# A change to a kernel

A Trainium2 kernel in Tile for eight cores. Each change is traced through the code before it is run; then its result is given, and at the end why.

## The inputs

From the reference program:

~~~python
D_MODEL = 1024
BATCH = 1
SEQ = 512
DEPTH = 2
N_HEADS = 4
HEAD_DIM = D_MODEL // N_HEADS
BLOCK = 128
D_FF = 2816
N_EXPERTS = 8
TOP_K = 2
D_FF_EXPERT = D_FF // 4
PLE_DIM = 256
N_A = DEPTH // 2
N_B = DEPTH - N_A
N_DENSE = (DEPTH + 1) // 2
N_MOE = DEPTH // 2
DEEPNORM_ALPHA = (2.0 * DEPTH) ** 0.25
DEEPNORM_BETA = (8.0 * DEPTH) ** -0.25
FORGET_BIAS_INIT = 2.0
LN_EPS = 1e-5
kernel_name = "yoco_stickbreak_fox_moe_deepnorm"
_drawn_inputs = setup_float32
def setup_float32(seed: int = 0) -> dict:
    key = jax.random.key(0)
    ks = jax.random.split(key, 20)
    d = D_MODEL
    f32 = jnp.float32
    sd = d ** -0.5
    beta = DEEPNORM_BETA
    nrm = lambda k, shape: jax.random.normal(k, shape, f32)
    x = nrm(ks[0], (BATCH, SEQ, d))
    p = nrm(ks[1], (DEPTH, BATCH, SEQ, PLE_DIM))
    qkv_col_scale = jnp.concatenate([jnp.ones((2 * d,), f32), jnp.full((d,), beta, f32)])
    a_w_qkv = nrm(ks[2], (N_A, d, 3 * d)) * sd * qkv_col_scale
    a_w_o = nrm(ks[3], (N_A, d, d)) * sd * beta
    kvf_col_scale = jnp.concatenate([jnp.ones((d,), f32), jnp.full((d,), beta, f32),
                                     jnp.ones((N_HEADS,), f32)])
    kvf_w = nrm(ks[4], (d, 2 * d + N_HEADS)) * sd * kvf_col_scale
    kvf_b_f = FORGET_BIAS_INIT + 0.1 * nrm(ks[5], (N_HEADS,))
    b_w_q = nrm(ks[6], (N_B, d, d)) * sd
    b_w_o = nrm(ks[7], (N_B, d, d)) * sd * beta
    ffn_w_gu = nrm(ks[8], (N_DENSE, d, 2 * D_FF)) * sd
    ffn_w_down = nrm(ks[9], (N_DENSE, D_FF, d)) * (D_FF ** -0.5) * beta
    moe_w_router = nrm(ks[10], (N_MOE, d, N_EXPERTS)) * sd
    moe_w_gu = nrm(ks[11], (N_MOE, N_EXPERTS, d, 2 * D_FF_EXPERT)) * sd
    moe_w_down = nrm(ks[12], (N_MOE, N_EXPERTS, D_FF_EXPERT, d)) * (D_FF_EXPERT ** -0.5) * beta
    ple_w_proj = nrm(ks[13], (DEPTH, PLE_DIM, d)) * (PLE_DIM ** -0.5) * beta
    ple_w_gate = nrm(ks[14], (DEPTH, d, d)) * sd
    ln_g = 1.0 + 0.02 * nrm(ks[15], (DEPTH, 2, d))
    ln_b = 0.02 * nrm(ks[16], (DEPTH, 2, d))
    return {"x": x, "p": p, "a_w_qkv": a_w_qkv, "a_w_o": a_w_o,
            "kvf_w": kvf_w, "kvf_b_f": kvf_b_f, "b_w_q": b_w_q, "b_w_o": b_w_o,
            "ffn_w_gu": ffn_w_gu, "ffn_w_down": ffn_w_down,
            "moe_w_router": moe_w_router, "moe_w_gu": moe_w_gu, "moe_w_down": moe_w_down,
            "ple_w_proj": ple_w_proj, "ple_w_gate": ple_w_gate,
            "ln_g": ln_g, "ln_b": ln_b}
def setup_float32(seed=0):
    import zlib
    import numpy as np
    out = dict(_drawn_inputs(seed))
    spreads = {}
    factors = {'kvf_b_f': 64.0}
    for name, (base, spread) in spreads.items():
        noise = np.random.default_rng([zlib.crc32(name.encode()), seed]).standard_normal(out[name].shape)
        drawn = base * np.exp(spread * noise) if base else spread * noise
        out[name] = jnp.asarray(drawn.astype(out[name].dtype))
    for name, factor in factors.items():
        out[name] = (out[name] * factor).astype(out[name].dtype)
    return out
def setup_inputs():
    return {k: jnp.asarray(v).astype(jnp.bfloat16) for k, v in setup_float32(0).items()}
~~~

## The kernel

This version passes the check below. Lines that stand in the diff are not repeated here, as marked.

~~~python
import numpy as np
import ml_dtypes
import concourse.bass as bass
from concourse import mybir
BF = mybir.dt.bfloat16
F32 = mybir.dt.float32
ACT = mybir.ActivationFunctionType
ALU = mybir.AluOpType
AX = mybir.AxisListType
PSUM = bass.MemoryType.PSUM
G8 = [list(range(8))]
ALPHA = float((2.0 * 2) ** 0.25)
EPS = 1e-5
SCALE = 1.0 / 16.0
NEG = -1.0e30
ALL8 = ("core_a", "core_b", "hbm")
def input_shard_spec():
    return {
        "p": (None, None, ALL8, None),
        "ffn_w_down": (None, ALL8, None),
        "moe_w_gu": (None, ALL8, None, None),
# ... lines 22 to 28 stand in the diff
    c[:, 256:384] = 1.0
# ... lines 30 to 35 stand in the diff
    for core in range(8):
        p = core % 2
        q = np.arange(64)
        tok = 64 * (q // 32) + 32 * p + q % 32
        out[core, :, 0:64] = (np.arange(128)[:, None] < tok[None, :])
        q = np.arange(128)
        tok = 64 * (q // 32) + 32 * p + q % 32
        out[core, :, 64:320] = np.where(np.arange(256)[None, :] <= tok[:, None], 0.0, NEG)
    return out.reshape(8 * 128, -1).astype(ml_dtypes.bfloat16)
def kernel(tc, ins, outs):
    nc = tc.nc
    out = outs[0]
    x = ins["x"][0]
    V, S, P, T = nc.vector, nc.scalar, nc.gpsimd, nc.tensor
    c_static = nc.inline_tensor(_static_consts(), "c_static")
    c_core = nc.inline_tensor(_core_consts(), "c_core")
    pid_s = nc.sync.partition_id()
    pid_v = nc.vector.partition_id()
    h_s = pid_s // 2
    p_v = pid_v % 2
    ctx = []
    LNEXP = "natural_log_exp_and_others"
    def order(a, b, cls=mybir.DependencyClass.NoSync):
        tc.add_manual_dep(a.ins, b.ins.name, mybir.DependencyInfo(cls, mybir.DependencyReason.DATA), reason="order")
        return a
    def gate_on(dmas, b):
        for d in dmas:
            order(d, b, mybir.DependencyClass.Sync)
    def pool(name, bufs=1, **kw):
        cm = tc.tile_pool(name=name, bufs=bufs, **kw)
        ctx.append(cm)
        return cm.__enter__()
    const = pool("const")
    wts = pool("wts")
    act = pool("act")
    tmp = pool("tmp", bufs=2)
    ex = pool("ex")
    ps = pool("ps", bufs=8, space=PSUM)
# ... lines 74 to 84 stand in the diff
    def load(name, shape, src, tag=None):
        t = wts.tile(shape, BF, name=name, tag=tag or name)
        nc.sync.dma_start(out=t[:], in_=src)
        return t
    wqkv = ins["a_w_qkv"][0].rearrange("(k q) n -> q k n", q=128)
# ... lines 90 to 95 stand in the diff
    maskB = cc_t[:, 64:320]
    lnp = const.tile([64, 128], BF, name="lnp")
# ... lines 98 to 106 stand in the diff
        return nc.sync.dma_start(out=out_, in_=in_)
    def load8(t, src, n=2):
        v = src.rearrange("(k q) n -> q k n", q=128)
        w = 8 // n
        return [dma(t[:, i * w:(i + 1) * w], v[:, i * w:(i + 1) * w]) for i in range(n)]
    wo_a = wts.tile([128, 8, 1024], BF, name="wo_a", tag="wo")
    load8(wo_a, ins["a_w_o"][0])
    wgu = wts.tile([128, 2, 8, 352], BF, name="wgu")
    gsrc = ins["ffn_w_gu"][0].rearrange("(k q) n -> q k n", q=128)
    for j in range(2):
        dma(wgu[:, j], gsrc[:, :, bass.ds(pid_s * 352 + 2816 * j, 352)])
    wdn = wts.tile([128, 3, 1024], BF, name="wdn")
    dsrc = ins["ffn_w_down"][0]
    dma(wdn[:, 0:2], dsrc[0:256].rearrange("(k q) n -> q k n", q=128))
    dma(wdn[0:96, 2], dsrc[256:352])
    wproj = {}
    def load_proj(i):
# ... lines 124 to 167 stand in the diff
            for k in range(2):
                T.matmul(b[:, m * 64:(m + 1) * 64], lhsT=wproj[l][:, k, m * 128:(m + 1) * 128], rhs=pT[:, l, k, :],
                         start=(k == 0), stop=(k == 1))
        t = act.tile([128, 512], F32, name=f"proj{l}")
        V.tensor_copy(t[:], b[:])
        return t
    OFF = [0, 256, 448, 576, 640]
    def proj_T(wt, rhs_of_k, n, dst, nm):
        for m in range(2):
            b = bank(nm)
            for k in range(8):
                T.matmul(b[:, 0:n], lhsT=wt[:, k, m * 128:(m + 1) * 128], rhs=rhs_of_k(k), start=(k == 0), stop=(k == 7))
            (V.tensor_copy if m == 0 else S.copy)(dst[:, m, :], b[:, 0:n])
# ... lines 181 to 187 stand in the diff
    zb = [bank("z0"), bank("z1")]
    zslot = [zb[0][:, 0:256], zb[0][:, 256:448], zb[1][:, 0:128], zb[1][:, 128:192]]
    for kb in range(4):
        for m in range(2):
            T.matmul(zslot[kb], lhsT=kT[:, m, kb * 128:(kb + 1) * 128], rhs=qT[:, m, kb * 64:256], start=(m == 0), stop=(m == 1))
    S.preload_act_table(ACT.Softplus)
    for b, lo, hi in ((zb[0], 0, 448), (zb[1], 448, 640)):
        n = hi - lo
        last = S.activation(spf[:, lo:hi], b[:, 0:n], ACT.Softplus, scale=SCALE)
        V.scalar_tensor_tensor(ls[:, lo:hi], b[:, 0:n], SCALE, spf[:, lo:hi], op0=ALU.mult, op1=ALU.subtract)
        P.tensor_copy(spb[:, lo:hi], spf[:, lo:hi])
    order(S.preload_act_table_set(LNEXP), last)
    for kb in range(4):
        V.tensor_tensor(spb[:, OFF[kb]:OFF[kb] + 64], spf[:, OFF[kb]:OFF[kb] + 64], maskA, op=ALU.mult)
    v_sb = act.tile([128, 4, 256], BF, name="v_sb", tag="v_sb")
    for c in range(4):
        b = bank("vp")
        for k in range(8):
            T.matmul(b[:, 0:256], lhsT=xT[:, k, c * 128:(c + 1) * 128], rhs=wa[2][:, k, :], start=(k == 0), stop=(k == 7))
        (V.tensor_copy if c % 2 == 0 else S.copy)(v_sb[:, c, :], b[:, 0:256])
    tb = [bank("t0"), bank("t1")]
    tslot = [tb[0][:, 0:256], tb[0][:, 256:448], tb[1][:, 0:128], tb[1][:, 128:192]]
    for kb in range(4):
        T.matmul(tslot[kb], lhsT=tri_tail, rhs=spb[:, OFF[kb]:OFF[kb + 1]], start=True, stop=(kb == 3))
        for j in range(kb + 1, 4):
            n = 256 - 64 * j
            T.matmul(tslot[kb][:, (j - kb) * 64:(j - kb) * 64 + n], lhsT=ones, rhs=spb[:, OFF[j]:OFF[j + 1]],
                     start=False, stop=(j == 3))
    aT = act.tile([128, 640], BF, name="aT")
    for b, lo, hi in ((tb[0], 0, 448), (tb[1], 448, 640)):
        V.tensor_tensor(ls[:, lo:hi], ls[:, lo:hi], b[:, 0:hi - lo], op=ALU.subtract)
        S.activation(aT[:, lo:hi], ls[:, lo:hi], ACT.Exp)
    for kb in range(4):
        V.tensor_tensor(aT[:, OFF[kb]:OFF[kb] + 64], aT[:, OFF[kb]:OFF[kb] + 64], maskA, op=ALU.mult)
    def attn_out(lhs, rhs_of, dst, nm):
        osend = act.tile([128, 8, 64], BF, name=nm)
        for m in range(2):
            b = bank("o")
            for kb in range(4):
                T.matmul(b[:, kb * 64:256], lhsT=lhs[:, kb, m * 128:(m + 1) * 128], rhs=rhs_of(kb),
                         start=(kb == 0), stop=(kb == 3))
# ... lines 229 to 284 stand in the diff
            w = min(128, ff - c * 128)
            bg, bu = bank("g"), bank("u")
            for k in range(8):
                i = T.matmul(bg[0:w, :], lhsT=gslice(k, c * 128, w), rhs=rview(src, k), start=(k == 0), stop=(k == 7))
            for k in range(8):
                T.matmul(bu[0:w, :], lhsT=uslice(k, c * 128, w), rhs=rview(src, k), start=(k == 0), stop=(k == 7))
            if c == 0:
                first_mm[0] = i
# ... lines 293 to 300 stand in the diff
            for m4 in range(4):
                m = half * 4 + m4
                b = bank("y")
                for c in range(nch):
                    w = min(128, ff - c * 128)
                    T.matmul(b[:, :], lhsT=wd[0:w, c, m * 128:(m + 1) * 128], rhs=hT[0:w, c], start=(c == 0), stop=(c == nch - 1))
                (V.tensor_copy if m % 2 == 0 else S.copy)(ys[:, :, m4 * 64:(m4 + 1) * 64],
# ... lines 308 to 321 stand in the diff
    wbv = wts.tile([128, 8, 257], BF, name="wbv", tag="wqkv2")
    wbq = wts.tile([128, 8, 256], BF, name="wbq", tag="wqkv0")
    bf_bc = const.tile([128, 1], BF, name="bf_bc")
    wrt = const.tile([128, 8, 8], BF, name="wrt")
    wo_b = wts.tile([128, 8, 1024], BF, name="wo_b", tag="wo")
    with nc.allow_non_contiguous_dma(reason="forget column"):
        gate_on([dma(wbv[:, :, 0:256], kvs[:, :, bass.ds(h_s * 256 + 1024, 256)]),
                 dma(wbv[:, :, 256:257], kvs[:, :, bass.ds(h_s + 2048, 1)]),
                 dma(wb[:], kvs[:, :, bass.ds(h_s * 256, 256)]),
                 dma(wbq[:], ins["b_w_q"][0].rearrange("(k q) n -> q k n", q=128)[:, :, bass.ds(h_s * 256, 256)]),
                 dma(bf_bc[:], ins["kvf_b_f"][None, bass.ds(h_s, 1)].to_broadcast([128, 1])),
# ... lines 333 to 374 stand in the diff
            wpg_b = wts.tile([128, 8, 1024], BF, name="wpg_b", tag="wpg")
            wmdn = wts.tile([128, 6, 1024], BF, name="wmdn")
            msrc = ins["moe_w_down"][0, 0]
            gate_on([dma(wmdn[:, 0:5], msrc[0:640].rearrange("(k q) n -> q k n", q=128)),
                     dma(wmdn[0:64, 5], msrc[640:704]),
                     *load8(wpg_b, ins["ple_w_gate"][1])], i)
        (V.tensor_copy if c % 2 == 0 else S.copy)(v2[:, c, :], b[:, 0:256])
    bff = const.tile([128, 1], F32, name="bff")
    V.tensor_copy(bff[:], bf_bc[:])
    V.tensor_scalar(ft[:], ft[:], bff[:, 0:1], None, op0=ALU.add)
    fa = act.tile([128, 4], F32, name="fa")
    S.activation(fa[:], ft[:], ACT.Abs)
    S.activation(fa[:], fa[:], ACT.Exp, scale=-1.0)
    S.activation(fa[:], fa[:], ACT.Ln, bias=1.0)
    fm = act.tile([128, 4], F32, name="fm")
    V.tensor_scalar(fm[:], ft[:], -1.0, 0.0, op0=ALU.mult, op1=ALU.max)
    V.tensor_tensor(fm[:], fm[:], fa[:], op=ALU.add)
    V.tensor_scalar(fm[:], fm[:], 16.0, None, op0=ALU.mult)
    lhi = act.tile([128, 4], BF, name="lhi")
    lhf = act.tile([128, 4], F32, name="lhf")
    llo = act.tile([128, 4], BF, name="llo")
    V.tensor_copy(lhi[:], fm[:])
    V.tensor_copy(lhf[:], lhi[:])
    V.tensor_tensor(llo[:], fm[:], lhf[:], op=ALU.subtract)
    lbc = act.tile([128, 4, 2, 128], BF, name="lbc", tag="lbc")
# ... lines 400 to 408 stand in the diff
    PT = act.tile([128, 640], BF, name="PT")
    for j in range(2):
        n = 256 * (j + 1)
        b = bank("zB")
        for m in range(2):
            T.matmul(b[:, 0:n], lhsT=qT2[:, m, j * 128:(j + 1) * 128], rhs=kT2[:, m, 0:n], start=(m == 0), stop=False)
        for c in range(2 * (j + 1)):
            for hl in range(2):
                T.matmul(b[:, c * 128:n], lhsT=lbc[:, c, hl, :], rhs=U[:, 0:n - c * 128], start=False, stop=False)
        T.matmul(b[:, n - 256:n], lhsT=ident, rhs=maskB, start=False, stop=True)
        mx = tmp.tile([128, 1], F32, name="mx", tag="mx")
        V.tensor_reduce(mx[:], b[:, 0:n], axis=AX.X, op=ALU.max)
        V.tensor_scalar(mx[:], mx[:], -SCALE, None, op0=ALU.mult)
        pe = act.tile([128, 512], F32, name="pe", tag="psg")
        sm = tmp.tile([128, 1], F32, name="sm", tag="sm")
        S.activation(pe[:, 0:n], b[:, 0:n], ACT.Exp, scale=SCALE, bias=mx[:, 0:1], accum_out=sm[:])
        V.reciprocal(sm[:], sm[:])
        pb = tmp.tile([128, 512], BF, name="pb", tag="pb")
        V.tensor_scalar(pb[:, 0:n], pe[:, 0:n], sm[:, 0:1], None, op0=ALU.mult)
        tpb = bank("ptp", BF)
        for kb in range(2 * (j + 1)):
            T.transpose(tpb[:, kb * 128:(kb + 1) * 128], pb[:, kb * 128:(kb + 1) * 128], ident)
        for kb in range(2 * (j + 1)):
            q0 = max(64 * kb, 128 * j)
            w = 128 * (j + 1) - q0
# ... lines 434 to 450 stand in the diff
    sel = act.tile([64, 8], BF, name="sel")
    V.tensor_scalar(sel[:], lg[:], srt[:, 1:2], None, op0=ALU.is_ge)
    b = bank("pos")
    T.matmul(b[0:64, 0:8], lhsT=sc[0:64, 384:448], rhs=sel[:], start=True, stop=True)
    T.matmul(b[:, 8:16], lhsT=ones[0:64, :], rhs=sel[:], start=True, stop=True)
    posm = act.tile([64, 8], F32, name="posm")
    V.tensor_tensor(posm[:], b[0:64, 0:8], sel[:], op=ALU.mult)
    slot = act.tile([64, 4, 8, 16], BF, name="slot", tag="kT")
    def slots(c):
# ... lines 460 to 466 stand in the diff
            for k in range(2):
                T.matmul(b[:, k * 256:(k + 1) * 256], lhsT=x3tok[:, (k2 * 2 + k) * 128:(k2 * 2 + k + 1) * 128],
                         rhs=slot[:, 2 * h:2 * h + 2].rearrange("t c e s -> t e c s"), start=True, stop=True)
            (V.tensor_copy if k2 % 2 == 0 else S.copy)(
                xsend[h][:, :, k2 * 64:(k2 + 1) * 64].rearrange("q e (k s) -> q e k s", s=32),
                b[:, :].rearrange("q (k e s) -> q e k s", k=2, e=8))
        a2a(xd[h], xsend[h])
    slots(0)
    slots(1)
    dispatch(0)
    V.tensor_copy(xsend[1][:, :, 256:264], b[:, 8:16].unsqueeze(2).to_broadcast([128, 8, 8]))
# ... lines 478 to 483 stand in the diff
    S.activation(num[:], num[:], ACT.Exp)
    den = act.tile([64, 1], F32, name="den")
    V.tensor_scalar(den[:], num[:, 8:9], 1.0, None, op0=ALU.add)
    V.reciprocal(den[:], den[:])
    gt = act.tile([64, 8], BF, name="gt")
    V.tensor_scalar(gt[:], num[:, 0:8], den[:, 0:1], None, op0=ALU.mult)
    gslot = act.tile([64, 4, 128], BF, name="gslot", tag="qT")
    V.tensor_tensor(gslot[:].rearrange("t c (e s) -> t c e s", s=16), slot[:],
# ... lines 492 to 498 stand in the diff
    yret = [yA_r[i // 2][:].rearrange("q r f -> q (r f)")[:, (i % 2) * 1024:(i % 2) * 1024 + 1024] for i in range(4)]
    ysend = [tmp.tile([128, 2, 1024], BF, name=f"ysend{h}", tag="ys") for h in range(2)]
    def expert_h(h):
        for c in range(6):
            w = min(128, 704 - c * 128)
            bg, bu = bank("g"), bank("u")
            for bb, o in ((bg, 0), (bu, 704)):
                for k in range(8):
                    T.matmul(bb[0:w, 0:256], lhsT=wmgu[:, k, o + c * 128:o + c * 128 + w],
                             rhs=xd[h][:, :, k * 32:(k + 1) * 32].rearrange("q r (c s) -> q c r s", s=16),
                             start=(k == 0), stop=(k == 7))
            sg = tmp.tile([128, 256], BF, name="sg", tag="sg")
            last = S.activation(sg[0:w], bg[0:w, 0:256], ACT.Silu)
            V.tensor_tensor(hB[0:w, h, c], bu[0:w, 0:256], sg[0:w], op=ALU.mult)
        return last
    def expert_y(h, send):
        for c2 in range(2):
            for n in range(2):
                b = bank("y")
                for c in range(6):
                    w = min(128, 704 - c * 128)
                    T.matmul(b[:, :], lhsT=hB[0:w, h, c, c2 * 128:(c2 + 1) * 128], rhs=wmdn[0:w, c, n * 512:(n + 1) * 512],
                             start=(c == 0), stop=(c == 5))
                (V.tensor_copy if n == 0 else S.copy)(ysend[h][:, c2, n * 512:(n + 1) * 512], b[:, :])
            if send:
# ... lines 524 to 530 stand in the diff
    ET = mybir.EngineType
    fv = nc.values_load(flag[:], engines=(ET.PE, ET.Activation, ET.DVE), min_val=0, max_val=64)
    with tc.If(fv > 32):
        expert_h(1)
        expert_y(1, False)
    S.preload_act_table_set(LNEXP)
# ... lines 537 to 560 stand in the diff
~~~

## The check

Each version is built for the chip and then run in the instruction-level simulator with its race detector on. The run must end, and the outputs must be finite and agree with the reference within bounds. A version can fail by a data race, a semaphore race, a deadlock, NaN or inf, wrong values, a read of memory that it has not written, or a refusal by the build. The simulator fills memory that was never written with NaN and refuses most reads of bytes that still belong to an earlier tile. Tile gives a tile its slot at its first write; tiles of one tag take their slots in the order in which the code first writes them, while other ready work may be reordered; a deadlock over slots is found when the kernel is built.

## Change 1, to the kernel above

~~~diff
--- before.py
+++ after.py
@@ -22,7 +22,7 @@
         "moe_w_down": (None, ALL8, None, None),
     }
 def _static_consts():
-    c = np.zeros((128, 128 * 5 + 64), np.float32)
+    c = np.zeros((128, 128 * 6 + 64), np.float32)
     i = np.arange(128)
     c[:, 0:128] = np.eye(128)
     c[:, 128:256] = (i[:, None] > i[None, :])
@@ -30,6 +30,7 @@
     c[:, 384:512] = (i[:, None] <= i[None, :])
     c[:, 512:640] = 1.0
     c[:, 640:704] = np.arange(1, 65)[None, :]
+    c[:, 704:832] = 1.0 / 1024.0
     return c.astype(ml_dtypes.bfloat16)
 def _core_consts():
     out = np.zeros((8, 128, 64 + 256), np.float32)
@@ -74,11 +75,13 @@
     def bank(name="bank", dt=F32):
         n = 512 if dt == F32 else 1024
         return ps.tile([128, n], dt, name=name, tag="bank")
-    sc = const.tile([128, 704], BF, name="sc")
-    nc.sync.dma_start(out=sc[:], in_=c_static[:, :])
-    ident = sc[:, 0:128]
+    sc = const.tile([128, 832], BF, name="sc")
+    ident_t = const.tile([128, 128], BF, name="ident_t")
+    nc.sync.dma_start(out=ident_t[:], in_=c_static[:, 0:128])
+    ident = ident_t[:, :]
     tri_tail = sc[:, 128:256]
     ones = sc[:, 256:384]
+    ones_avg = sc[:, 704:832]
     x_sb = act.tile([128, 4, 1024], BF, name="x_sb", tag="big8")
     for c in range(4):
         nc.sync.dma_start(out=x_sb[:, c, :], in_=x[c * 128:(c + 1) * 128, :])
@@ -90,6 +93,7 @@
     wa = [wts.tile([128, 8, 256], BF, name=f"wa{j}", tag=f"wqkv{j}") for j in range(3)]
     for j in (1, 0, 2):
         nc.sync.dma_start(out=wa[j][:], in_=wqkv[:, :, bass.ds(h_s * 256 + 1024 * j, 256)])
+    nc.sync.dma_start(out=sc[:], in_=c_static[:, :])
     cc_t = const.tile([128, 320], BF, name="cc_t")
     nc.sync.dma_start(out=cc_t[:], in_=c_core[bass.ds(pid_s * 128, 128), :])
     maskA = cc_t[:, 0:64]
@@ -98,9 +102,6 @@
     for j, nm in enumerate(("ln_g", "ln_b")):
         nc.sync.dma_start(out=lnp[j * 32:(j + 1) * 32, :], in_=ins[nm].rearrange("i j (k q) -> (i j k) q", q=128))
     lng = const.tile([128, 2, 2, 2, 8], F32, name="lng")
-    b = bank("tp", BF)
-    T.transpose(b[:, 0:64], lnp[:], sc[0:64, 0:64])
-    V.tensor_copy(lng[:].rearrange("q a i j k -> q (a i j k)"), b[:, 0:64])
     p_sb = act.tile([64, 2, 256], BF, name="p_sb")
     nc.sync.dma_start(out=p_sb[:], in_=ins["p"][:, 0].rearrange("l t c -> t l c"))
     def dma(out_, in_):
@@ -124,44 +125,36 @@
         wproj[i] = wts.tile([128, 2, 1024], BF, name=f"wproj{i}", tag="wproj")
         return [dma(wproj[i][:], ins["ple_w_proj"][i].rearrange("(k q) n -> q k n", q=128))]
     load_proj(0)
-    onesf = const.tile([128, 128], F32, name="onesf")
-    V.memset(onesf[:], 1.0 / 1024.0)
     def exch(name, shape, dt=BF):
         return ex.tile(shape, dt, name=name)
     oA_r = exch("oA_r", [128, 8, 64])
-    x1_r = exch("x1_r", [128, 8, 520])
+    x1_r = [exch(f"x1_r{h}", [128, 8, 256 + 8 * h]) for h in range(2)]
     yA_r = [exch(f"yA_r{i}", [128, 8, 256]) for i in range(2)]
-    x2_r = exch("x2_r", [128, 8, 512])
+    x2_r = [exch(f"x2_r{h}", [128, 4, 512]) for h in range(2)]
     oB_r = exch("oB_r", [128, 8, 64])
-    allbufs = [oA_r, x1_r, *yA_r, x2_r, oB_r]
-    ccm = tc.collective(replica_groups=G8, shared_outs=[b[:] for b in allbufs], sems=15)
+    allbufs = [oA_r, *x1_r, *yA_r, *x2_r, oB_r]
+    ccm = tc.collective(replica_groups=G8, shared_outs=[b[:] for b in allbufs], sems=19)
     cc = ccm.__enter__()
     semi = iter(cc.sems)
     def a2a(dst, src, pat="R p S f -> S p R f"):
         sm = next(semi)
         inc = cc.remote_dma_broadcast_einops(dst[:], src[:], remote_sem=sm, rearrange=pat)
         cc.wait_inc(sm, inc, acquire=[dst[:]])
-    def allg(dst, src):
+    def allg(dst, src, pat="R p f -> S p R f"):
         sm = next(semi)
-        inc = cc.remote_dma_broadcast_einops(dst[:], src[:], remote_sem=sm, repeat="R p f -> S p R f")
+        inc = cc.remote_dma_broadcast_einops(dst[:], src[:], remote_sem=sm, repeat=pat)
         cc.wait_inc(sm, inc, acquire=[dst[:]])
     xT = act.tile([128, 8, 512], BF, name="xT", tag="xT")
-    for k in range(8):
+    for c in range(4):
         b = bank("tp", BF)
-        for c in range(4):
-            T.transpose(b[:, c * 128:(c + 1) * 128], x_sb[:, c, k * 128:(k + 1) * 128], ident)
-        (V.tensor_copy if k % 2 == 0 else S.copy)(xT[:, k, :], b[:, 0:512])
-    xqT = act.tile([128, 8, 256], BF, name="xqT", tag="xq")
-    V.tensor_copy(xqT[:].rearrange("q k (m s) -> q k m s", s=32),
-                  xT[:].rearrange("q k (m s) -> q k m s", s=64)[:, :, :, bass.ds(p_v * 32, 32)])
-    x0 = act.tile([128, 8, 64], F32, name="x0")
-    V.tensor_copy(x0[:], xT[:, :, bass.ds(pid_v * 64, 64)])
-    pT = act.tile([128, 2, 2, 64], BF, name="pT")
-    b = bank("tp", BF)
-    for l in range(2):
-        for k in range(2):
-            T.transpose(b[:, (l * 2 + k) * 64:(l * 2 + k + 1) * 64], p_sb[:, l, k * 128:(k + 1) * 128], sc[0:64, 0:64])
-    V.tensor_copy(pT[:].rearrange("q l k t -> q (l k t)"), b[:, 0:256])
+        for k in range(8):
+            T.transpose(b[:, k * 128:(k + 1) * 128], x_sb[:, c, k * 128:(k + 1) * 128], ident)
+        V.tensor_copy(xT[:, 0:4, c * 128:(c + 1) * 128], b[:, 0:512].rearrange("q (k t) -> q k t", t=128))
+        S.copy(xT[:, 4:8, c * 128:(c + 1) * 128], b[:, 512:1024].rearrange("q (k t) -> q k t", t=128))
+    pid_t = nc.tensor.partition_id()
+    p_t = pid_t % 2
+    def own_q(xk):
+        return xk.rearrange("q (m s) -> q m s", s=64)[:, :, bass.ds(p_t * 32, 32)]
     def ple_proj(l):
         b = bank("proj")
         for m in range(8):
@@ -181,7 +174,7 @@
     kT = act.tile([128, 2, 512], BF, name="kT", tag="kT")
     proj_T(wa[1], lambda k: xT[:, k, :], 512, kT, "kTp")
     qT = act.tile([128, 2, 256], BF, name="qT", tag="qT")
-    proj_T(wa[0], lambda k: xqT[:, k, :], 256, qT, "qTp")
+    proj_T(wa[0], lambda k: own_q(xT[:, k, :]), 256, qT, "qTp")
     spf = act.tile([128, 640], F32, name="spf")
     spb = act.tile([128, 640], BF, name="spb")
     ls = act.tile([128, 640], F32, name="ls")
@@ -229,56 +222,96 @@
             (V.tensor_copy if m == 0 else S.copy)(osend[:, :, m * 32:(m + 1) * 32],
                                                   b[:, 0:256].rearrange("q (s t) -> q s t", t=32))
         a2a(dst, osend)
+    x0 = act.tile([128, 512], F32, name="x0", tag="xf")
+    V.tensor_copy(x0[:].rearrange("q (k t) -> q k t", t=64), xT[:, :, bass.ds(pid_v * 64, 64)])
+    lng = const.tile([128, 2, 2, 2, 8], F32, name="lng")
+    b = bank("tp", BF)
+    T.transpose(b[:, 0:64], lnp[:], ident[0:64, 0:64])
+    V.tensor_copy(lng[:].rearrange("q a i j k -> q (a i j k)"), b[:, 0:64])
+    pT = act.tile([128, 2, 2, 64], BF, name="pT")
+    b = bank("tp", BF)
+    for l in range(2):
+        for k in range(2):
+            T.transpose(b[:, (l * 2 + k) * 64:(l * 2 + k + 1) * 64], p_sb[:, l, k * 128:(k + 1) * 128], ident[0:64, 0:64])
+    V.tensor_copy(pT[:].rearrange("q l k t -> q (l k t)"), b[:, 0:256])
     attn_out(v_sb, lambda kb: aT[:, OFF[kb]:OFF[kb + 1]], oA_r, "oA_s")
     first_mm = [None]
-    def wo_mm(wo, src):
-        b = bank("mix")
+    def hv(t, h):
+        return t[:, h * 256:(h + 1) * 256].rearrange("q (k t) -> q k t", t=64)
+    def zbanks(xf, nm):
+        hi = act.tile([128, 512], BF, name=nm + "hi", tag="rhi")
+        lo = act.tile([128, 512], BF, name=nm + "lo", tag="rlo")
+        S.mul(hi[:], xf[:], ALPHA)
+        V.scalar_tensor_tensor(lo[:], xf[:], ALPHA, hi[:], op0=ALU.mult, op1=ALU.subtract)
+        bs = []
+        for h in range(2):
+            b = bank("zz")
+            T.matmul(b[:, 0:256], lhsT=ident, rhs=hi[:, h * 256:(h + 1) * 256], start=True, stop=False)
+            T.matmul(b[:, 0:256], lhsT=ident, rhs=lo[:, h * 256:(h + 1) * 256], start=False, stop=False)
+            bs.append(b)
+        return bs
+    def wo_mm(bs, wo, src):
         r = src[:].rearrange("q (h p) (m t) -> q h m p t", p=2, m=2)
         for n in range(8):
             for k in range(8):
-                i = T.matmul(b[:, n * 64:(n + 1) * 64], lhsT=wo[:, k, n * 128:(n + 1) * 128], rhs=r[:, k // 2, k % 2],
-                             start=(k == 0), stop=(k == 7))
+                i = T.matmul(bs[n // 4][:, (n % 4) * 64:(n % 4 + 1) * 64], lhsT=wo[:, k, n * 128:(n + 1) * 128],
+                             rhs=r[:, k // 2, k % 2], start=False, stop=(k == 7))
                 if n == 0 and k == 0:
                     first_mm[0] = i
-        return b
-    def layer_norm(parts, res, i, j, nm, nxt):
-        zz = act.tile([128, 8, 2, 64], F32, name="zz", tag="xq")
-        for b, k0, k1 in parts:
-            V.scalar_tensor_tensor(zz[:, k0:k1, 0], res[:, k0:k1], ALPHA,
-                                   b[:, 0:(k1 - k0) * 64].rearrange("q (k t) -> q k t", t=64), op0=ALU.mult, op1=ALU.add)
-            S.activation(zz[:, k0:k1, 1], zz[:, k0:k1, 0], ACT.Square)
+    def layer_norm(bs, i, j, nm, nxt):
+        eng = (V, P)
+        def par(a, h):
+            return lng[:, a, i, j, 4 * h:4 * h + 4].unsqueeze(2).to_broadcast([128, 4, 64])
+        def bc(t):
+            return t.unsqueeze(1).to_broadcast([128, 4, 64])
+        zs = act.tile([128, 8, 2, 64], BF, name="zs", tag="zs")
+        zg = [act.tile([128, 4, 64], F32, name=f"zg{h}", tag=f"zg{h}") for h in range(2)]
         st = bank("st")
-        for k in range(8):
-            T.matmul(st[:, 0:128], lhsT=onesf[:], rhs=zz[:, k], start=(k == 0), stop=(k == 7))
-        mv = tmp.tile([128, 128], F32, name="mv", tag="mv")
-        V.tensor_copy(mv[:], st[:, 0:128])
-        mean, e2 = mv[:, 0:64], mv[:, 64:128]
+        for h in range(2):
+            src = bs[h][:, 0:256].rearrange("q (k t) -> q k t", t=64)
+            V.tensor_copy(zs[:, 4 * h:4 * h + 4, 0], src)
+            S.activation(zs[:, 4 * h:4 * h + 4, 1], src, ACT.Square)
+            V.tensor_tensor(zg[h][:], src, par(0, h), op=ALU.mult)
+            for k in range(4 * h, 4 * h + 4):
+                T.matmul(st[:, 0:128], lhsT=ones_avg, rhs=zs[:, k], start=(k == 0), stop=(k == 7))
+        mean = tmp.tile([128, 64], F32, name="mean", tag="mean")
+        msq = tmp.tile([128, 64], F32, name="msq", tag="msq")
         rs = tmp.tile([128, 64], F32, name="rs", tag="rs")
-        nm_ = tmp.tile([128, 64], F32, name="nmr", tag="nmr")
-        V.tensor_tensor(rs[:], mean, mean, op=ALU.mult)
-        V.tensor_tensor(rs[:], e2, rs[:], op=ALU.subtract)
+        mg = [tmp.tile([128, 4, 64], F32, name=f"mg{h}", tag=f"mg{h}") for h in range(2)]
+        S.activation(msq[:], st[:, 0:64], ACT.Square)
+        V.tensor_copy(mean[:], st[:, 0:64])
+        P.tensor_tensor(mg[1][:], bc(mean), par(0, 1), op=ALU.mult)
+        V.tensor_tensor(rs[:], st[:, 64:128], msq[:], op=ALU.subtract)
         V.tensor_scalar(rs[:], rs[:], 0.0, EPS, op0=ALU.max, op1=ALU.add)
         S.activation(rs[:], rs[:], ACT.Ln)
         last = S.activation(rs[:], rs[:], ACT.Exp, scale=-0.5)
         order(S.preload_act_table(nxt), last)
-        V.tensor_tensor(nm_[:], mean, rs[:], op=ALU.mult)
-        zf = act.tile([128, 8, 64], F32, name=nm + "f", tag="res" + nm[0])
-        zb16 = act.tile([128, 512], BF, name=nm + "b", tag="resb" + nm[0])
-        V.tensor_tensor(zf[:], zz[:, :, 0], rs[:].unsqueeze(1).to_broadcast([128, 8, 64]), op=ALU.mult)
-        V.tensor_tensor(zf[:], zf[:], nm_[:].unsqueeze(1).to_broadcast([128, 8, 64]), op=ALU.subtract)
-        for k in range(8):
-            V.tensor_scalar(zf[:, k], zf[:, k], lng[:, 0, i, j, k:k + 1], lng[:, 1, i, j, k:k + 1], op0=ALU.mult, op1=ALU.add)
-        V.tensor_copy(zb16[:].rearrange("q (k t) -> q k t", t=64), zf[:])
-        return zb16, zf
-    mixA = wo_mm(wo_a, oA_r)
+        V.tensor_tensor(mg[0][:], bc(mean), par(0, 0), op=ALU.mult)
+        xb = []
+        for h in range(2):
+            eng[h].tensor_tensor(zg[h][:], zg[h][:], mg[h][:], op=ALU.subtract)
+            eng[h].tensor_tensor(zg[h][:], zg[h][:], bc(rs), op=ALU.mult)
+            t = act.tile([128, 256], BF, name=f"{nm}b{h}", tag=f"xb{h}")
+            eng[h].tensor_tensor(t[:].rearrange("q (k t) -> q k t", t=64), zg[h][:], par(1, h), op=ALU.add)
+            xb.append(t)
+        def full():
+            xf = act.tile([128, 512], F32, name=nm + "f", tag="xf")
+            for h in range(2):
+                P.tensor_tensor(hv(xf, h), zg[h][:], par(1, h), op=ALU.add)
+            return xf
+        return xb, full
+    zA = zbanks(x0, "x0")
+    wo_mm(zA, wo_a, oA_r)
     wpg_a = wts.tile([128, 8, 1024], BF, name="wpg_a", tag="wpg")
     gate_on(load8(wpg_a, ins["ple_w_gate"][0]), first_mm[0])
-    x1b, x1f = layer_norm([(mixA, 0, 8)], x0, 0, 0, "x1", ACT.Silu)
-    allg(x1_r[:, :, 0:512], x1b)
+    x1b, x1full = layer_norm(zA, 0, 0, "x1", ACT.Silu)
+    for h in range(2):
+        allg(x1_r[h][:, :, 0:256], x1b[h])
+    zA = zbanks(x1full(), "x1")
     projA = ple_proj(0)
     def rview(t, k):
-        return t[:, :, k * 64:(k + 1) * 64]
-    def swiglu(gslice, uslice, ff, src, wd, dst, nm, gate=None):
+        return t[k // 4][:, :, (k % 4) * 64:(k % 4 + 1) * 64]
+    def swiglu(gslice, uslice, ff, src, wd, dst, nm):
         nch = (ff + 127) // 128
         hT = act.tile([128, nch, 512], BF, name=nm + "h", tag="xT")
         for c in range(nch):
@@ -293,8 +326,6 @@
             sg = tmp.tile([128, 512], BF, name="sg", tag="sg")
             last = S.activation(sg[0:w], bg[0:w, :], ACT.Silu)
             V.tensor_tensor(hT[0:w, c], bu[0:w, :], sg[0:w], op=ALU.mult)
-            if gate is not None:
-                V.tensor_tensor(hT[0:w, c], hT[0:w, c], gate()[0:w], op=ALU.mult)
         order(S.preload_act_table_set(LNEXP), last)
         for half in range(2):
             ys = tmp.tile([128, 8, 256], BF, name="ys", tag="ys")
@@ -308,14 +339,10 @@
                                                           b[:, :].rearrange("q (s t) -> q s t", t=64))
             a2a(dst[half], ys)
     first_rs = [None]
-    def rsum(src):
-        parts = []
-        for half in range(2):
-            b = bank("rs")
+    def rsum(bs, src):
+        for h in range(2):
             for r in range(8):
-                first_rs[0] = T.matmul(b[:, 0:256], lhsT=ident, rhs=src[half][:, r, :], start=(r == 0), stop=(r == 7))
-            parts.append((b, half * 4, half * 4 + 4))
-        return parts
+                first_rs[0] = T.matmul(bs[h][:, 0:256], lhsT=ident, rhs=src[h][:, r, :], start=False, stop=(r == 7))
     swiglu(lambda k, c, w: wgu[:, 0, k, c:c + w], lambda k, c, w: wgu[:, 1, k, c:c + w], 352, x1_r, wdn, yA_r, "fA")
     kvs = ins["kvf_w"].rearrange("(k q) n -> q k n", q=128)
     wb = wts.tile([128, 8, 256], BF, name="wbk", tag="wqkv1")
@@ -333,42 +360,42 @@
                  dma(wrt[:], ins["moe_w_router"][0].rearrange("(k q) n -> q k n", q=128)),
                  *load_proj(1),
                  *load8(wo_b, ins["b_w_o"][0])], first_mm[0])
-    rsA = rsum(yA_r)
+    rsum(zA, yA_r)
     wmgu = wts.tile([128, 8, 1408], BF, name="wmgu")
     gate_on(load8(wmgu, ins["moe_w_gu"][0, 0]), first_rs[0])
-    y1b, y1f = layer_norm(rsA, x1f, 0, 1, "y1", ACT.Sigmoid)
-    def ple(wg, yb, yf, proj, nm):
-        b = bank("pg")
-        for n in range(8):
-            for k in range(8):
-                T.matmul(b[:, n * 64:(n + 1) * 64], lhsT=wg[:, k, n * 128:(n + 1) * 128], rhs=yb[:, k * 64:(k + 1) * 64],
-                         start=(k == 0), stop=(k == 7))
-        sg = act.tile([128, 512], F32, name="psg", tag="psg")
-        last = S.activation(sg[:], b[:], ACT.Sigmoid)
-        order(S.preload_act_table_set(LNEXP), last)
-        V.tensor_tensor(sg[:], sg[:], proj[:], op=ALU.mult)
-        of = act.tile([128, 8, 64], F32, name=nm + "f", tag="plef")
-        V.tensor_tensor(of[:].rearrange("q k t -> q (k t)"), sg[:], yf[:].rearrange("q k t -> q (k t)"), op=ALU.add)
-        ob = act.tile([128, 512], BF, name=nm + "b")
-        V.tensor_copy(ob[:], of[:].rearrange("q k t -> q (k t)"))
-        return ob, of
-    x2b, x2f = ple(wpg_a, y1b, y1f, projA, "x2")
-    allg(x2_r, x2b)
+    y1b, y1full = layer_norm(zA, 0, 1, "y1", ACT.Sigmoid)
+    def ple(wg, yb, yfull, proj, nm, after):
+        yf = yfull()
+        xf = act.tile([128, 512], F32, name=nm + "f", tag="plef")
+        for h in range(2):
+            b = bank("pg")
+            for n in range(4 * h, 4 * h + 4):
+                for k in range(8):
+                    T.matmul(b[:, (n % 4) * 64:(n % 4 + 1) * 64], lhsT=wg[:, k, n * 128:(n + 1) * 128],
+                             rhs=yb[k // 4][:, (k % 4) * 64:(k % 4 + 1) * 64], start=(k == 0), stop=(k == 7))
+            cs = slice(h * 256, (h + 1) * 256)
+            sg = tmp.tile([128, 256], F32, name="psg", tag="psg")
+            last = S.activation(sg[:], b[:, 0:256], ACT.Sigmoid)
+            if h == 1:
+                order(S.preload_act_table_set(LNEXP), last)
+            V.tensor_tensor(sg[:], sg[:], proj[:, cs], op=ALU.mult)
+            ob = act.tile([128, 256], BF, name=f"{nm}b{h}", tag=f"plb{h}")
+            V.tensor_tensor(ob[:], sg[:], yf[:, cs], op=ALU.add)
+            after(h, ob)
+            P.tensor_tensor(xf[:, cs], sg[:], yf[:, cs], op=ALU.add)
+        return xf
+    x2f = ple(wpg_a, y1b, y1full, projA, "x2",
+              lambda h, ob: allg(x2_r[h], ob[:].rearrange("q (k t) -> q k t", t=64), "R p k t -> S p k (R t)"))
+    zB = zbanks(x2f, "x2")
     projB = ple_proj(1)
-    xq2 = act.tile([128, 8, 8, 32], BF, name="xq2", tag="xq")
-    V.tensor_copy(xq2[:].rearrange("q k m s -> q m k s"),
-                  x2_r[:].rearrange("q m (k s) -> q m k s", s=64)[:, :, :, bass.ds(p_v * 32, 32)])
-    x2c = act.tile([128, 8, 8, 64], BF, name="x2c", tag="big8")
-    for c in range(4):
-        (V.tensor_copy if c % 2 == 0 else P.tensor_copy)(
-            x2c[:, :, 2 * c:2 * c + 2, :].rearrange("q k r t -> q r k t"),
-            x2_r[:, 2 * c:2 * c + 2, :].rearrange("q r (k t) -> q r k t", t=64))
+    def x2k(k):
+        return x2_r[k // 4][:, k % 4, :]
     v2 = act.tile([128, 4, 256], BF, name="v2", tag="v_sb")
     ft = act.tile([128, 4], F32, name="ft")
     for c in range(4):
         b = bank("vp")
         for k in range(8):
-            T.matmul(b[:, 0:257], lhsT=x2c[:, k, 2 * c:2 * c + 2].rearrange("q r t -> q (r t)"), rhs=wbv[:, k, :],
+            T.matmul(b[:, 0:257], lhsT=x2k(k)[:, c * 128:(c + 1) * 128], rhs=wbv[:, k, :],
                      start=(k == 0), stop=(k == 7))
         i = V.tensor_copy(ft[:, c:c + 1], b[:, 256:257])
         if c == 0:
@@ -400,9 +427,9 @@
     for j, t in enumerate((lhi, llo)):
         V.tensor_copy(lbc[:, :, j, :], t[:].unsqueeze(2).to_broadcast([128, 4, 128]))
     kT2 = act.tile([128, 2, 512], BF, name="kT2", tag="kT")
-    proj_T(wb, lambda k: rview(x2_r, k), 512, kT2, "kTp")
+    proj_T(wb, x2k, 512, kT2, "kTp")
     qT2 = act.tile([128, 2, 256], BF, name="qT2", tag="qT")
-    proj_T(wbq, lambda k: xq2[:, k].rearrange("q m s -> q (m s)"), 256, qT2, "qTp")
+    proj_T(wbq, lambda k: own_q(x2k(k)), 256, qT2, "qTp")
     U = const.tile([128, 512], BF, name="U")
     V.tensor_copy(U[:, 0:128], sc[:, 384:512])
     V.memset(U[:, 128:512], 1.0)
@@ -434,17 +461,18 @@
             V.tensor_copy(PT[:, OFF[kb] + q0 - 64 * kb:OFF[kb] + q0 - 64 * kb + w],
                           tpb[:, kb * 128 + q0 - 128 * j:kb * 128 + q0 - 128 * j + w])
     attn_out(v2, lambda kb: PT[:, OFF[kb]:OFF[kb + 1]], oB_r, "oB_s")
-    mixB = wo_mm(wo_b, oB_r)
-    x3b, x3f = layer_norm([(mixB, 0, 8)], x2f, 1, 0, "x3", ACT.Silu)
+    wo_mm(zB, wo_b, oB_r)
+    x3b, x3full = layer_norm(zB, 1, 0, "x3", ACT.Silu)
+    x3k = [x3b[k // 4][:, (k % 4) * 64:(k % 4 + 1) * 64] for k in range(8)]
     b = bank("rt")
     for k in range(8):
-        T.matmul(b[0:64, 0:8], lhsT=x3b[:, k * 64:(k + 1) * 64], rhs=wrt[:, k, :], start=(k == 0), stop=(k == 7))
+        T.matmul(b[0:64, 0:8], lhsT=x3k[k], rhs=wrt[:, k, :], start=(k == 0), stop=(k == 7))
     lg = act.tile([64, 8], F32, name="lg")
     V.tensor_copy(lg[:], b[0:64, 0:8])
     x3tok = act.tile([64, 1024], BF, name="x3tok", tag="v_sb")
     bt = bank("xtk", BF)
     for k in range(8):
-        T.transpose(bt[0:64, k * 128:(k + 1) * 128], x3b[:, k * 64:(k + 1) * 64], ident)
+        T.transpose(bt[0:64, k * 128:(k + 1) * 128], x3k[k], ident)
     S.copy(x3tok[:], bt[0:64, :])
     srt = act.tile([64, 8], F32, name="srt")
     V.max(srt[:], lg[:])
@@ -460,7 +488,7 @@
         V.tensor_tensor(slot[:, c], sc[0:64, 640 + c * 16:656 + c * 16].unsqueeze(1).to_broadcast([64, 8, 16]),
                         posm[:].unsqueeze(2).to_broadcast([64, 8, 16]), op=ALU.is_equal)
     xsend = [wts.tile([128, 8, 256], BF, name="xs0", tag="wqkv0"), act.tile([128, 8, 264], BF, name="xs1", tag="big8")]
-    xd = [x1_r[:, :, 0:256], x1_r[:, :, 256:520]]
+    xd = [x1_r[0][:], x1_r[1][:]]
     def dispatch(h):
         for k2 in range(4):
             b = bank("xd")
@@ -478,6 +506,7 @@
     slots(2)
     slots(3)
     dispatch(1)
+    zB = zbanks(x3full(), "x3")
     num = act.tile([64, 9], F32, name="num")
     V.tensor_scalar(num[:, 0:8], lg[:], srt[:, 0:1], None, op0=ALU.subtract)
     V.tensor_tensor(num[:, 8:9], srt[:, 1:2], srt[:, 0:1], op=ALU.subtract)
@@ -492,7 +521,7 @@
                     gt[:].unsqueeze(1).unsqueeze(3).to_broadcast([64, 4, 8, 16]), op=ALU.mult)
     b = bank("gT", BF)
     for c in range(4):
-        T.transpose(b[:, c * 64:(c + 1) * 64], gslot[:, c], sc[0:64, 0:64])
+        T.transpose(b[:, c * 64:(c + 1) * 64], gslot[:, c], ident[0:64, 0:64])
     gT = act.tile([128, 4, 64], BF, name="gT")
     V.tensor_copy(gT[:].rearrange("q c t -> q (c t)"), b[:, 0:256])
     hB = act.tile([128, 2, 6, 256], BF, name="hB", tag="xT")
@@ -524,7 +553,7 @@
                 a2a(yret[2 * h + c2], ysend[h][:, c2], "R (S s) f -> S (R s) f")
     P.memset(ysend[1][:], 0.0)
     mxc = act.tile([1, 1], F32, name="mxc")
-    V.tensor_reduce(mxc[:], x1_r[0:1, :, 512], axis=AX.X, op=ALU.max)
+    V.tensor_reduce(mxc[:], x1_r[1][0:1, :, 256], axis=AX.X, op=ALU.max)
     flag = act.tile([1, 1], mybir.dt.int32, name="flag")
     V.tensor_copy(flag[:], mxc[:])
     last = expert_h(0)
@@ -537,24 +566,25 @@
     for c2 in range(2):
         a2a(yret[2 + c2], ysend[1][:, c2], "R (S s) f -> S (R s) f")
     expert_y(0, True)
-    b = bank("moe")
     for n in range(8):
         for c in (2, 3, 0, 1):
-            T.matmul(b[:, n * 64:(n + 1) * 64], lhsT=yret[c][:, n * 128:(n + 1) * 128], rhs=gT[:, c],
-                     start=(c == 2), stop=(c == 1))
-    y2b, y2f = layer_norm([(b, 0, 8)], x3f, 1, 1, "y2", ACT.Sigmoid)
-    ob, of = ple(wpg_b, y2b, y2f, projB, "fo")
-    b = bank("otp", BF)
-    for k in range(8):
-        T.transpose(b[0:64, k * 128:(k + 1) * 128], ob[:, k * 64:(k + 1) * 64], ident)
-    fin = act.tile([64, 1024], BF, name="fin")
-    V.tensor_copy(fin[:, 0:512], b[0:64, 0:512])
-    S.copy(fin[:, 512:1024], b[0:64, 512:1024])
-    allg(x1_r[0:64, :, 0:512], fin[:, 0:512])
-    allg(x2_r[0:64], fin[:, 512:1024])
+            T.matmul(zB[n // 4][:, (n % 4) * 64:(n % 4 + 1) * 64], lhsT=yret[c][:, n * 128:(n + 1) * 128], rhs=gT[:, c],
+                     start=False, stop=(c == 1))
+    y2b, y2full = layer_norm(zB, 1, 1, "y2", ACT.Sigmoid)
+    fin_r = [x1_r[0][0:64], x1_r[1][0:64, :, 0:256], x2_r[0][0:64].rearrange("q k (a f) -> q (k a) f", f=256),
+             x2_r[1][0:64].rearrange("q k (a f) -> q (k a) f", f=256)]
+    def emit(h, ob):
+        b = bank("otp", BF)
+        for k in range(4):
+            T.transpose(b[0:64, k * 128:(k + 1) * 128], ob[:, k * 64:(k + 1) * 64], ident)
+        for q in range(2):
+            fin = act.tile([64, 256], BF, name=f"fin{h}{q}")
+            (V.tensor_copy if q == 0 else S.copy)(fin[:], b[0:64, q * 256:(q + 1) * 256])
+            allg(fin_r[2 * h + q], fin)
+    ple(wpg_b, y2b, y2full, projB, "fo", emit)
     ccm.__exit__(None, None, None)
     fo = out[0].rearrange("(r t) d -> t r d", t=64)
-    nc.sync.dma_start(out=fo[:, :, 0:512], in_=x1_r[0:64, :, 0:512])
-    nc.sync.dma_start(out=fo[:, :, 512:1024], in_=x2_r[0:64])
+    for q in range(4):
+        nc.sync.dma_start(out=fo[:, :, q * 256:(q + 1) * 256], in_=fin_r[q])
     for cm in reversed(ctx):
         cm.__exit__(None, None, None)
~~~

### Trace

**Step 1. Hunks in order.**
- Constants: `c` grows to 128 × 832; columns 704:832 hold 1/1024.
- `sc` is [128, 832]; new `ident_t` has its own first DMA; `ones_avg` slices `sc`; `sc` loads after `wa`.
- `lng`, `pT`, `x0` move below the `attn_out` definition; `onesf` and `xqT` go.
- `x1_r` becomes widths 256 and 264; `x2_r` becomes two [128, 4, 512]; `sems` goes 15 → 19.
- `allg` takes a pattern. `xT` is built per token block. `own_q` slices on TensorE with `p_t`.
- New `zbanks`, `wo_mm`, `layer_norm`, `rsum`: residuals enter PSUM by identity matmuls, and the bank pair is held for long.
- `rview`, `swiglu`, `ple`, `x2k`, router, dispatch views, flag read, MoE combine, output gather and final stores follow.

**Step 2. Constants.** 128·6 + 64 = 832, and 704 + 128 = 832. 1/1024 is a power of two, exact in bf16. Is `sc` sliced before its bytes arrive? `tri_tail = sc[:, 128:256]` is only a view; its first reader, the `tslot` matmul, comes after `nc.sync.dma_start(out=sc[:], ...)`. The early transposes use `ident`, written by its own DMA. All former `sc[0:64, 0:64]` operands become `ident[0:64, 0:64]`.

**Step 3. `xT`.** For c = 0, eight transposes fill b[:, 0:1024] bf16, which is 2048 bytes, one bank. V copies k 0..3 and S copies k 4..7 into columns 0:128; c = 3 ends at column 512. V and S reading one bank would collide unless ordered; Tile serializes two engines on one bank within a tensor.

**Step 4. `own_q`.** `xT[:, k, :]` is [128, 512], viewed [128, 8, 64], then 32 columns at `p_t * 32`: 8 × 32 = 256, matching `b[:, 0:256]`. p_t is 0 or 1, so the last column is 63 of 64. Element order (m, s) equals the old copy's. The register belongs to `nc.tensor`, the engine that uses it. Partitions still come from dim 0.

**Step 5. PSUM flags.** Does any later start clear a held sum? `zbanks` writes `b[:, 0:256]` with start on hi, then lo without; every bit in those columns is set. `wo_mm` n = 0 adds to bs[0] columns 0:64, n = 3 to 192:256, n = 7 to bs[1] 192:256, all `start=False`. `rsum` adds over 0:256, and the MoE combine adds like `wo_mm`. The Trainium skill's PSUM page says a starting matmul clears bits only in its own bank; no other group shares these banks. Each column ends with a stop. No later start clears a held sum.

**Step 6. Bank slots.** Can holding two of eight banks deadlock? Between `zA = zbanks(x1full())` and its layer norm, each `proj`, `g`, `u`, `y` tile is evacuated without needing zA. Six slots serve them; slots come from a free pool, so the held pair blocks nobody. zB across attention B: `zB`, `ptp`, `o`, `vp` are likewise transient. x3's pair is allocated after x2's pair was consumed in the x3 norm, and expert banks, inside the If too, need two at a time. No cycle.

**Step 7. Layer norm.** z = PSUM; `zs` holds z and z² in bf16; `ones_avg` gives mean and E[z²] in f32. Variance = E[z²] − mean², clamped, + EPS, then exp(−0.5 ln). Output = (z·g − mean·g)·rs + b, equal to the old formula. bf16 rounding enters only statistics averaged over 1024 features, so the error is small. ALPHA·x as hi + lo keeps about 16 bits.

Operands: `P.tensor_tensor` takes `mean`, `lng`, `zg`, `mg`, `rs`, all SBUF. Each V instruction has one PSUM tensor at most: `src` with `par`, `st` with `msq`. S and V share `st` and `bs[h]` under Tile's serialization. `lng` is written before the first norm.

**Step 8. Single-buffer tags.** `xf`: x0 is last read in `zbanks(x0)`, before `x1full` writes. `zg0/1`: x1's last reader is `x1full`, y1's is `yfull()` at the top of `ple`, x3's is `x3full` after `dispatch(1)`; each precedes the next norm. `xb`: x1b is sent before y1b, x3b is transposed before y2b. `plef`: x2f is read by `zbanks(x2f)`. hT replaces `xT` after the x0 copy. No later read needs a replaced tile.

**Step 9. Semaphores.** Calls: oA 1, x1 2, yA 2, x2 2, oB 1, dispatch 2, yret 4, final 4 = 18 of 19. Before: 14 of 15. The same spare remains.

**Step 10. Gather shapes.** x1: [128, 256] into slot R of [128, 8, 256]. x2: `ob` [128, 4, 64] goes to k, columns R·64 .. R·64+63 of 512, so `x2k(5)` = `x2_r[1][:, 1, :]` is feature chunk 5 in token order. For v2, c = 3 takes columns 384:512. `xd[1]` is 264 wide, matching `xsend[1]`; the flag moves from column 512 to 256 of the second buffer. The composed `(R t)` has a counterpart in the printed `(R s)`.

**Step 11. Remote overwrite.** Can a peer's dispatch land on `x1_r` still being read? A sender must have received oB from every core; oB follows x2, which follows that core's yA, computed from all of its hT, hence after its x1 reads. Final writes require all yret: both experts' xd reads precede their sends, `ysend[1]` leaving after the If. `x2_r` reads precede oB. Ordered.

**Step 12. Output.** `fin_r[2]` is [64, 4, 512] regrouped to [64, 8, 256], contiguous. h = 1, q = 1 goes to fin_r[3], features 768:1024, stored at q·256. `emit` copies from one bank with V and S, serialized.

**Step 13. Space, bytes per partition, padded to 32.**
- wts: 4096 + 4096 + 4128 + 16384 + 11264 + 6144 + 4096 + 16384 + 22528 + 12288 = 101408.
- ex: 1024 + 4096 + 4224 + 8192 + 8192 + 1024 = 26752.
- const: 1664 + 256 + 640 + 256 + 256 + 32 + 128 + 32 + 1024 = 4288.
- act, older tags, with plef: 45312. New: xf 2048, rhi and rlo 2048, zs 2048, zg 2048, xb 1024, plb 1024, fin 2048 = 12288. Sum 57600.
- tmp doubled: ys 8192, sg 2048, mean/msq/rs 1536, mg 4096, psg 2048, mx/sm 128, pb 2048 = 20096.

Total 210144. The Trainium skill's SBUF page leaves about 208 KiB, so about 2,700 remain. It fits, closely.

**Step 14. Weighing.** No fault was met. The riskiest new access is accumulation into banks seeded much earlier; `start=True` on the hi matmul over `b[:, 0:256]` sets the bits, with only `start=False` afterwards. Residual doubt lies in the narrow space margin, the TensorE register slice and the `(R t)` pattern. The forecast is a pass.

Verdict before the run: it passes the check (chance of passing: 77 in 100).

### Result

The version deadlocked.

~~~text
concourse.bass_interp.DeadlockException: Deadlock detected!
Tile g_1362 (needed by I-1361, BassTileConditionalBlock from kernel.py::562) is waiting for a slot of tag 'bank' of pool 'ps' (bufs=8); only 2 of that tag's slots are held (by zz_1191, zz_1194), but this control-flow block can't start until as many are free as its body uses.
If the tiles on a line above must be live at the same time, raise bufs= for their tag or give some of them another tag.
Core 0, ins I-1521, InstRemoteDMABroadcastHostgenTriggerAnt from kernel.py::141 deadlocked waiting for instruction I-1495, InstTensorCopy from kernel.py::551 to complete in instruction I-1521
Core 0, ins I-1521, InstRemoteDMABroadcastHostgenTriggerAnt from kernel.py::141 deadlocked waiting for instruction I-1503, InstTensorCopy from kernel.py::551 to complete in instruction I-1521
Core 0, ins I-1522, InstRemoteWaitInc from kernel.py::142 deadlocked waiting for instruction I-1521, InstRemoteDMABroadcastHostgenTriggerAnt from kernel.py::141 to complete in instruction I-1522
Core 0, ins I-1523, InstRemoteDMABroadcastHostgenTriggerAnt from kernel.py::141 deadlocked waiting for instruction I-1522, InstRemoteWaitInc from kernel.py::142 to start in instruction I-1523
Core 0, ins I-1524, InstRemoteWaitInc from kernel.py::142 deadlocked waiting for instruction I-1523, InstRemoteDMABroadcastHostgenTriggerAnt from kernel.py::141 to complete in instruction I-1524
Core 0, ins I-1526, InstMatmult from kernel.py::549 deadlocked waiting for instruction I-1513, InstMatmult from kernel.py::549 to start in instruction I-1526
Core 0, ins I-1527, InstMatmult from kernel.py::549 deadlocked waiting for instruction I-1513, InstMatmult from concourse/ker
~~~

## Why change 1 failed

Another version passed the same check. Against the failing version:

~~~diff
--- before.py
+++ after.py
@@ -71,7 +71,8 @@
     act = pool("act")
     tmp = pool("tmp", bufs=2)
     ex = pool("ex")
-    ps = pool("ps", bufs=8, space=PSUM)
+    ps = pool("ps", bufs=6, space=PSUM)
+    psz = pool("psz", bufs=2, space=PSUM)
     def bank(name="bank", dt=F32):
         n = 512 if dt == F32 else 1024
         return ps.tile([128, n], dt, name=name, tag="bank")
@@ -101,7 +102,6 @@
     lnp = const.tile([64, 128], BF, name="lnp")
     for j, nm in enumerate(("ln_g", "ln_b")):
         nc.sync.dma_start(out=lnp[j * 32:(j + 1) * 32, :], in_=ins[nm].rearrange("i j (k q) -> (i j k) q", q=128))
-    lng = const.tile([128, 2, 2, 2, 8], F32, name="lng")
     p_sb = act.tile([64, 2, 256], BF, name="p_sb")
     nc.sync.dma_start(out=p_sb[:], in_=ins["p"][:, 0].rearrange("l t c -> t l c"))
     def dma(out_, in_):
@@ -245,7 +245,7 @@
         V.scalar_tensor_tensor(lo[:], xf[:], ALPHA, hi[:], op0=ALU.mult, op1=ALU.subtract)
         bs = []
         for h in range(2):
-            b = bank("zz")
+            b = psz.tile([128, 512], F32, name="zz", tag="zz")
             T.matmul(b[:, 0:256], lhsT=ident, rhs=hi[:, h * 256:(h + 1) * 256], start=True, stop=False)
             T.matmul(b[:, 0:256], lhsT=ident, rhs=lo[:, h * 256:(h + 1) * 256], start=False, stop=False)
             bs.append(b)
@@ -255,7 +255,7 @@
         for n in range(8):
             for k in range(8):
                 i = T.matmul(bs[n // 4][:, (n % 4) * 64:(n % 4 + 1) * 64], lhsT=wo[:, k, n * 128:(n + 1) * 128],
-                             rhs=r[:, k // 2, k % 2], start=False, stop=(k == 7))
+                             rhs=r[:, k // 2, k % 2], start=False, stop=(k == 7 and n % 4 == 3))
                 if n == 0 and k == 0:
                     first_mm[0] = i
     def layer_norm(bs, i, j, nm, nxt):
@@ -569,7 +569,7 @@
     for n in range(8):
         for c in (2, 3, 0, 1):
             T.matmul(zB[n // 4][:, (n % 4) * 64:(n % 4 + 1) * 64], lhsT=yret[c][:, n * 128:(n + 1) * 128], rhs=gT[:, c],
-                     start=False, stop=(c == 1))
+                     start=False, stop=(c == 1 and n % 4 == 3))
     y2b, y2full = layer_norm(zB, 1, 1, "y2", ACT.Sigmoid)
     fin_r = [x1_r[0][0:64], x1_r[1][0:64, :, 0:256], x2_r[0][0:64].rearrange("q k (a f) -> q (k a) f", f=256),
              x2_r[1][0:64].rearrange("q k (a f) -> q (k a) f", f=256)]
~~~

The message names tile `g_1362`, needed by the conditional block I-1361. It asks for a slot of tag `bank`, of which two are held by `zz_1191` and `zz_1194`. The rule comes from the message: such a block "can't start until as many are free as its body uses".

The block is `with tc.If(fv > 32):` around `expert_h(1)` and `expert_y(1, False)`. Its body makes 6 × 2 `g`/`u` tiles and 4 `y` tiles, 16 in all. The message does not print the number demanded. Capped at the pool it would be 8 (inferred); in any case it exceeds the 6 left.

The two holders are the pair that `zB = zbanks(x3full(), "x3")` opens before the block: only `zbanks` makes `zz` tiles, and every earlier pair is last read by a norm whose result the block's flag depends on. They are freed only after the combine adds into them and the `y2` norm reads them. That combine also reads `yret`, whose `ysend[1]` half is sent after the block. So the block waits for the banks and the banks wait for the block.

The earlier kernel added the residual from SBUF and opened `bank("moe")` after the block, so no bank was held across it.

The repair's `psz.tile(...)` with `bufs=2`, beside `ps` at `bufs=6`, removes the fault. All six `bank` slots can then fall free for the block, and 6 + 2 fills eight banks. This is a cure, since the cycle no longer exists.

On a chip. The build stops while the instructions are being ordered, so no program exists and nothing reaches a chip.

The trace in hindsight. Step 6 went wrong: "expert banks, inside the If too, need two at a time. No cycle." It judged the block by tiles live together, as for straight-line code. It assumed without checking that a block takes slots one by one while it runs. Its claim that "the held pair blocks nobody" is false for the same reason.

The printed code showed the exposure. `zB = zbanks(x3full(), "x3")` stands before `with tc.If(fv > 32):` and its last use stands after. The body's 16 `bank` tiles far exceed six free slots, and a Tile `If` is scheduled as one discrete unit. Step 14 then looked only at accumulation flags in that pair, not at its lifetime across the block.

Step 1 says `lng` moves. The change adds a second `lng = const.tile(...)` and leaves the first in place, unwritten; the message does not blame it. Recounted, the 18 collective calls and the 210144 bytes stand.

To carry over. When a change makes a PSUM tile live across a `tc.If` whose body does not use it, count all tiles of its tag that the body uses, up to `bufs`, and check that many slots can be free before the block starts; tiles live together inside the body are the wrong count.
